# A change to a kernel

A Trainium2 kernel in raw Bass. Each change is traced through the code before it is run; then its result is given, and at the end why.

## The inputs

From the reference program:

~~~python
D_MODEL = 1024
BATCH = 1
SEQ = 512
DEPTH = 2
N_META = 16
N_A_LAYERS = DEPTH // 2
N_B_LAYERS = DEPTH - N_A_LAYERS
CONV_WIDTH = 31
HEAD_DIM = 64
N_HEADS = D_MODEL // HEAD_DIM
N_KV_HEADS = 4
Q_PER_KV = N_HEADS // N_KV_HEADS
WINDOW = 128
BLOCK = 128
D_FF = -(-8 * D_MODEL // (3 * 256)) * 256
NORM_EPS = 1e-6
NEG_INF = -1e30
kernel_name = "yoco_conformer_swa_sink_hybrid"
_drawn_inputs = setup_inputs
def setup_inputs(seed: int = 0) -> dict:
    key = jax.random.key(seed)
    ks = jax.random.split(key, 21)
    out_scale = (2 * DEPTH) ** -0.5
    kvd = 2 * N_KV_HEADS * HEAD_DIM
    qd = N_HEADS * HEAD_DIM
    def nrm(k, shape, scale):
        return jax.random.normal(k, shape, jnp.float32) * scale
    def gain(k, shape):
        return 1.0 + nrm(k, shape, 0.02)
    return {
        "x": nrm(ks[0], (BATCH, SEQ, D_MODEL), 1.0),
        "meta_tokens": nrm(ks[1], (N_META, D_MODEL), 1.0),
        "norm_mix": gain(ks[2], (DEPTH, D_MODEL)),
        "norm_ffn": gain(ks[3], (DEPTH, D_MODEL)),
        "conv_w_in": nrm(ks[4], (N_A_LAYERS, D_MODEL, 2 * D_MODEL), D_MODEL ** -0.5),
        "conv_b_in": nrm(ks[5], (N_A_LAYERS, 2 * D_MODEL), 0.02),
        "conv_dw": nrm(ks[6], (N_A_LAYERS, CONV_WIDTH, D_MODEL), CONV_WIDTH ** -0.5),
        "conv_ln_g": gain(ks[7], (N_A_LAYERS, D_MODEL)),
        "conv_ln_b": nrm(ks[8], (N_A_LAYERS, D_MODEL), 0.02),
        "conv_w_out": nrm(ks[9], (N_A_LAYERS, D_MODEL, D_MODEL), D_MODEL ** -0.5 * out_scale),
        "conv_b_out": nrm(ks[10], (N_A_LAYERS, D_MODEL), 0.02),
        "kv_norm": gain(ks[11], (D_MODEL,)),
        "w_kv": nrm(ks[12], (D_MODEL, kvd), D_MODEL ** -0.5),
        "k_norm": gain(ks[13], (HEAD_DIM,)),
        "w_q": nrm(ks[14], (N_B_LAYERS, D_MODEL, qd), D_MODEL ** -0.5),
        "q_norm": gain(ks[15], (N_B_LAYERS, HEAD_DIM)),
        "attn_sinks": nrm(ks[16], (N_B_LAYERS, N_HEADS), 0.5),
        "w_o": nrm(ks[17], (N_B_LAYERS, qd, D_MODEL), qd ** -0.5 * out_scale),
        "ffn_w_gate": nrm(ks[18], (DEPTH, D_MODEL, D_FF), D_MODEL ** -0.5),
        "ffn_w_up": nrm(ks[19], (DEPTH, D_MODEL, D_FF), D_MODEL ** -0.5),
        "ffn_w_down": nrm(ks[20], (DEPTH, D_FF, D_MODEL), D_FF ** -0.5 * out_scale),
    }
def setup_inputs(seed=0):
    import zlib
    import numpy as np
    out = dict(_drawn_inputs(seed))
    spreads = {}
    factors = {'norm_mix': 7.891,
     'norm_ffn': 5.262,
     'conv_b_in': 7.614,
     'conv_ln_g': 7.497,
     'conv_ln_b': 8.0,
     'kv_norm': 8.0,
     'k_norm': 8.0,
     'q_norm': 8.0,
     'attn_sinks': 8.0}
    for name, (base, spread) in spreads.items():
        noise = np.random.default_rng([zlib.crc32(name.encode()), seed]).standard_normal(out[name].shape)
        drawn = base * np.exp(spread * noise) if base else spread * noise
        out[name] = __import__('jax').numpy.asarray(drawn.astype(out[name].dtype))
    for name, factor in factors.items():
        out[name] = (out[name] * factor).astype(out[name].dtype)
    return out
~~~

## The kernel

This version passes the check below. Parts that the changes do not touch are left out, as marked.

~~~python
from contextlib import ExitStack
import concourse.bass as bass
from concourse import mybir
F32 = mybir.dt.float32
F32R = mybir.dt.float32r
ACT = mybir.ActivationFunctionType
ALU = mybir.AluOpType
AX_X = mybir.AxisListType.X
P = 128
EPS = 1e-6
# ... lines 11 to 17 stand in the diff
                 conv_w_out, conv_b_out, kv_norm, w_kv, k_norm, w_q, q_norm, attn_sinks, w_o,
                 ffn_w_gate, ffn_w_up, ffn_w_down, out):
    _, SEQ, D = x.shape
    META = meta_tokens.shape[0]
    T = META + SEQ
    KT = D // P
    HALF = T // 2
    TILES = SEQ // P
    TAPS = conv_dw.shape[1]
    PAD = TAPS - 1
    DVE_TAPS = TAPS - PE_TAPS
    DH = k_norm.shape[0]
    HEADS = attn_sinks.shape[1]
    GROUPS = w_kv.shape[1] // (2 * DH)
    PER = HEADS // GROUPS
    PAIRS = GROUPS // 2
    KV = GROUPS * DH
# ... lines 35 to 41 left out
    Q_GU, Q_DN = [[0, 0], [0, 0]], [[0, 0], [0, 0]]
    for s in range(2):
        Q_GU[0][s] = q; q += 2 * FH[s] // SLOTS
        Q_DN[0][s] = q; q += 2 * KT // SLOTS
    Q_KV = q; q += 1
    Q_Q = q; q += KT // SLOTS
    Q_O = q; q += KT // SLOTS
    for s in range(2):
        Q_GU[1][s] = q; q += 2 * FH[s] // SLOTS
        Q_DN[1][s] = q; q += 2 * KT // SLOTS
# ... lines 52 to 56 left out
    for L in range(2):
# ... lines 58 to 63 left out
    R_MIX0, R_MEAN, R_VAR, R_FFN0, R_MIX1, R_FFN1 = range(6)
# ... lines 65 to 67 left out
    rows = {}
    at = 0
    for name, n in (("mix0", KT), ("mix1", KT), ("ffn0", KT), ("ffn1", KT), ("b_in", 2 * KT), ("ln_g", KT),
                    ("ln_b", KT), ("b_out", KT), ("kv", KT)):
        rows[name] = at
        at += n
# ... lines 74 to 79 stand in the diff
        def sb(name, shape, dt, where=ctx):
            return where.enter_context(nc.sbuf_tensor(name, shape, dt))
        def sem(name):
            return ctx.enter_context(nc.semaphore(name))
        h = sb("h", [P, KT, T], F32)
        act_hi = sb("act_hi", [P, KT, T], F32R)
# ... lines 86 to 89 left out
        tmp = sb("tmp", [P, 4, T], F32)
        sq = sb("sq", [P, 2, T], F32)
        acc = sb("acc", [P, T], F32)
        rb = sb("rb", [P, T], F32)
# ... lines 94 to 101 stand in the diff
        gq = sb("gq", [P, DH], F32)
        gqk = sb("gqk", [P, DH], F32)
        st = sb("st", [P, 5, 5], F32)
        diag = tmp[:, 2:4, :].rearrange("p a t -> p (a t)")[:, 0:5 * P].rearrange("p (t n) -> p t n", t=5)
# ... lines 106 to 152 stand in the diff
        landed = [sem(f"landed{c}") for c in range(SLOTS)]
        landed2 = [sem(f"landed_second_half{c}") for c in range(SLOTS)]
        hi_done, lo_done, used = sem("w_hi_done"), sem("w_lo_done"), sem("w_used")
        consts, zeroed = sem("consts"), sem("acc_zeroed")
        turned, turned_out = sem("turned"), sem("turned_out")
        dw_split = sem("dw_split")
        sq_done, acc_added = sem("sq_done"), sem("acc_added")
        ahi_done, alo_done = sem("act_hi_done"), sem("act_lo_done")
# ... lines 161 to 166 left out
        cc_done, ln_mul, ln_silu, lnhi_done, lnlo_done = (sem("cc_done"), sem("ln_mul"), sem("ln_silu"),
                                                         sem("ln_hi_done"), sem("ln_lo_done"))
        silu_done, p_done, hidhi_done, hidlo_done = (sem("silu_done"), sem("hid_product"), sem("hid_hi_done"),
                                                     sem("hid_lo_done"))
# ... lines 171 to 183 stand in the diff
        tmp2k = tmp[:, :, :].rearrange("p a t -> p (a t)")[:, 0:(1 + TILES) * KV]
# ... lines 185 to 187 left out
        def slot_bank(o):
            return 2 * (o % 2)
        def pair_view(bank, cols=None):
# ... lines 191 to 193 left out
        def quad_loop(eng, start, count, body):
            body(start, True)
# ... lines 196 to 201 stand in the diff
            return sum(1 for s in STEPS[:r] if s > 1)
        @block.sync
        def _(sp):
# ... lines 205 to 232 left out
                def dn(qd, first):
                    for c in range(SLOTS):
                        col = col_of((qd - Q_DN[L][s]) * 2 + c // 2)
                        k0 = f0 + (c % 2) * PARTS[s]
                        load(qd, c, down[:, k0:k0 + PARTS[s], bass.ds(col, P)], PARTS[s])
# ... lines 238 to 266 left out
        def _(act):
# ... lines 268 to 290 left out
            def square(r, k, src, ready, count):
                act.wait_ge(ready, count)
                if not (isinstance(k, int) and k < 2):
                    act.wait_ge(acc_added, 8 * r + k - 1)
                return act.activation(sq[:, k_par[0], :], src, ACT.Square).then_inc(sq_done, 1)
            k_par = [0]
            def prep(r, k, gain, ready, count):
                k_par[0] = k % 2
                square(r, k, h[:, k, :], ready, count)
                act.activation(act_hi[:, k, :], h[:, k, :], ACT.Copy,
                               scale=par[:, rows[gain] + k:rows[gain] + k + 1]).then_inc(ahi_done, 1)
            def stat_sqrt(r):
                act.wait_ge(st_step, steps_before(r) + 1)
                act.activation(st[:, 1, :], st[:, 0, :], ACT.Sqrt).then_inc(st_sqrt, 1)
            for c in range(LAG_HI):
# ... lines 306 to 313 stand in the diff
                    ct = (qd - Q_IN) * 2 + e
                    hi(qd, 2 * e + LAG_HI)
# ... lines 316 to 343 left out
            def ffn(L, s, gain, round_):
# ... lines 345 to 365 left out
                def dn(qd, first):
                    for e in range(2):
# ... lines 368 to 370 left out
                        if s == 1 and L == 0:
# ... lines 372 to 374 left out
                            act.activation(sq[:, e, :], h[:, bass.ds(m, 1), :].rearrange("p a t -> p (a t)"),
# ... lines 376 to 396 stand in the diff
            ffn(0, 1, "mix1", R_MIX1)
            hi(Q_KV, LAG_HI)
            for t in range(1 + TILES):
# ... lines 400 to 405 left out
                else:
# ... lines 407 to 409 left out
                    act.activation(v_hi[:, t - 1, :], ps[:, 4 + (t - 1) % 2, KV:2 * KV], ACT.Copy,
                                   scale=st[:, 4, t - 1:t]).then_inc(vhi_done, 1)
            act.wait_ge(used, n_of(Q_KV, SLOTS))
            act.activation(v_hi[:, TILES, :], ps[:, 4 + TILES % 2, KV:2 * KV], ACT.Copy,
                           scale=st[:, 4, TILES:TILES + 1]).then_inc(vhi_done, 1)
            for c in range(LAG_HI):
                hi(Q_Q, c)
            act.wait_ge(kx_done, 1 + TILES)
            act.activation(tmp2k, kx[:, :, :].rearrange("p t n -> p (t n)"), ACT.Square).then_inc(ksq_done, 1)
# ... lines 419 to 442 stand in the diff
                act.activation(smx[:, w, 5, :], smx[:, w, 4, :], ACT.Exp).then_inc(p_exp, 1)
# ... lines 444 to 480 stand in the diff
                prep(R_FFN1, m, "ffn1", slot_free, O_O + m + 1)
# ... lines 482 to 484 left out
            for e in range(2):
# ... lines 486 to 497 stand in the diff
                               pattern=[[-1, P]], channel_multiplier=1).then_inc(consts, 1)
            pool.affine_select(out=blk2[:, :], in_=blk2[:, :], compare_op=ALU.is_ge, fill=0.0, base=0,
                               pattern=[[-DH, 2]], channel_multiplier=1).then_inc(consts, 1)
# ... lines 501 to 509 stand in the diff
                qd, c = (qd + c // SLOTS, c % SLOTS)
                if isinstance(qd, int) and qd >= QUADS:
                    return
                pool.wait_ge(hi_done, n_of(qd, c) + 1)
                pool.tensor_tensor(w_lo[:, c, :], raw[:, c, :], w_hi[:, c, :].bitcast(F32), ALU.subtract)\
                    .then_inc(lo_done, 1)
# ... lines 516 to 559 left out
            def ffn(L, s, round_):
                N = T if L == 0 else SEQ
# ... lines 562 to 574 left out
                def dn(qd, first):
                    for e in range(2):
                        m = (qd - Q_DN[L][s]) * 2 + e
                        lo(qd, 2 * e + LAG_LO)
                        lo(qd, 2 * e + 1 + LAG_LO)
                        if L == 0 and s == 1:
                            add(round_, m, sq[:, e, :], sq_done, 8 * SQ0[round_] + m + 1)
# ... lines 582 to 589 left out
            ffn(0, 1, R_MIX1)
# ... lines 591 to 598 stand in the diff
            ffn(1, 0, None)
            ffn(1, 1, None)
        @block.vector
        def _(dve):
# ... lines 603 to 618 left out
            def prep(r, k, gain):
                dve.wait_ge(ahi_done, 8 * PREP[r] + k + 1)
                dve.scalar_tensor_tensor(out=act_lo[:, k, :], in0=h[:, k, :],
                                         scalar=par[:, rows[gain] + k:rows[gain] + k + 1],
                                         in1=act_hi[:, k, :].bitcast(F32), op0=ALU.mult, op1=ALU.subtract)\
                   .then_inc(alo_done, 1)
# ... lines 625 to 635 left out
            def stats(r):
# ... lines 637 to 653 left out
                dve.tensor_copy(rb[:, 0:META], ps[:, 6, P:P + META]).then_inc(rb_done, 1)
                dve.tensor_copy(rb[:, META:T], ps[:, 7, :]).then_inc(rb_done, 1)
# ... lines 656 to 662 stand in the diff
                for e in range(2):
# ... lines 664 to 803 left out
            def kv_out(t):
                src = ps[:, 4 + t % 2, :]
                dve.wait_ge(vhi_done, t + 1)
# ... lines 807 to 812 stand in the diff
            kv_low(0)
# ... lines 814 to 821 left out
# ... lines 822 to 835 stand in the diff
            dve.wait_ge(k_step, 1)
            dve.tensor_scalar(rk[:, 0, :], rk[:, 3, :], 1.0 / DH, EPS, ALU.mult, ALU.add).then_inc(k_step, 1)
# ... lines 838 to 842 left out
            dve.tensor_tensor(k3, k3, rk[:, 4, :].unsqueeze(2).broadcast_to([P, NG, DH]), ALU.mult)\
               .then_inc(k_step, 1)
            dve.wait_ge(k_step, 8)
# ... lines 846 to 865 stand in the diff
                dve.tensor_scalar(rqs[:, a].rearrange("p r i b -> p (r i b)"), rq[:, 4, :], DH ** -0.5, None,
                                  ALU.mult).then_inc(rq_step, 1)
# ... lines 868 to 887 stand in the diff
                dve.wait_ge(m_step, 4 * u + 1)
                dve.tensor_tensor(smx[:, w, 2, :], smx[:, w, 1, :], sink, ALU.max).then_inc(m_step, 1)
                dve.wait_ge(m_step, 4 * u + 2)
# ... lines 891 to 948 stand in the diff
            for m in range(KT):
                dve.wait_ge(used, n_of(Q_O, m) + 1)
# ... lines 951 to 957 left out
# ... lines 958 to 964 stand in the diff
# ... lines 965 to 983 left out
            def three(outs, lhs, rhs_hi, rhs_lo, first, last):
                passes = ((lhs[0], rhs_hi), (lhs[0], rhs_lo), (lhs[1], rhs_hi))
                for n, (wt, rhs) in enumerate(passes):
                    for o_, r_ in zip(outs, rhs):
                        mm = pe.matmul(o_, wt, r_, start=first and n == 0, stop=last and n == 2)
                return mm
# ... lines 990 to 1081 left out
                def dn(qd, first):
                    for e in range(2):
                        m = (qd - Q_DN[L][s]) * 2 + e
                        for part in range(2):
                            product(qd, 2 * e + part, O_DN[L][s] + m, 2 * e, (hid_hi, hid_lo), PARTS[s],
                                    part * PARTS[s], wide, part == 0, part == 1,
                                    hidlo_done if first and e == 0 else None, G0[L][s], hid_cols)
                        if L == 1 and s == 1 and not (first and e == 0):
                            turn(qd, e - 1)
# ... lines 1091 to 1116 left out
            def q_product(j):
                c = j % 4
                pe.wait_ge(lo_done, n_of(Q_Q, j) + 1)
                if j == 0:
# ... lines 1121 to 1213 stand in the diff
# ... lines 1214 to 1216 left out
def kernel(**inputs):
# ... lines 1218 to 1222 left out
    for name in _INS:
        a = np.ascontiguousarray(inputs[name])
        arrays[f"in_{name}"] = a
        args.append(nc.dram_tensor(f"in_{name}", a.shape, mybir.dt.from_np(a.dtype), kind="ExternalInput").ap())
# ... lines 1227 to 1230 left out
~~~

## The check

Each version is built for the chip and then run in the instruction-level simulator with its race detector on. The run must end, and the outputs must be finite and agree with the reference within bounds. A version can fail by a data race, a semaphore race, a deadlock, NaN or inf, wrong values, a read of memory that it has not written, or a refusal by the build. The simulator fills memory that was never written with NaN and refuses most reads of bytes that still belong to an earlier tile.

## Change 1, to the kernel above

~~~diff
--- before.py
+++ after.py
@@ -11,7 +11,7 @@
 NEG = -1e30
 SLOTS = 4
 WIDE = 1024
-PE_TAPS = 8
+PE_TAPS = 10
 LAG_HI = 3
 LAG_LO = 2
 def trunk_kernel(nc, x, meta_tokens, norm_mix, norm_ffn, conv_w_in, conv_b_in, conv_dw, conv_ln_g, conv_ln_b,
@@ -74,6 +74,13 @@
     NROWS = at
     units = [(a, b, i) for a in range(PAIRS) for b in range(2) for i in range(TILES)]
     NU = len(units)
+    S_BANKS = [0, 1, 3]
+    KEYS = 4 * P + 2 * META
+    TILE_AT = [0, P + META, 2 * P + META, 3 * P + 2 * META]
+    META_AT = [P, 3 * P + META]
+    WINDOW_AT = [0, 0, P, 2 * P + META]
+    ORDER = [(None, 0, P), (0, P + META, P), (META, META + P, 0), (0, P + META, P)]
+    CONSTS = 13
     QJ = PAIRS * PER
     ctx = ExitStack()
     with ctx:
@@ -94,8 +101,8 @@
         ident = sb("ident", [P, P], F32)
         ones = sb("ones", [P, P], F32)
         blk2 = sb("blk2", [P, 2], F32)
-        mask = sb("mask", [P, META + 2 * P], F32)
-        mask0 = sb("mask0", [P, META + P], F32)
+        mask_a = sb("mask_a", [P, 2 * P + 2 * META], F32)
+        mask_b = sb("mask_b", [P, META + 2 * P], F32)
         par = sb("par", [P, NROWS], F32)
         sinks = sb("sinks", [P, HEADS], F32)
         gk = sb("gk", [P, DH], F32)
@@ -106,47 +113,52 @@
         rk = sb("rk", [P, 5, (1 + TILES) * GROUPS], F32)
         rq = sb("rq", [P, 5, 2 * PER * TILES], F32)
         rqs = sb("rqs", [P, PAIRS, PER, TILES, 2], F32)
-        smx = sb("smx", [P, 2, 8, PER], F32)
-        sden = sb("sden", [P, 2, PER], F32)
+        smx = sb("smx", [P, 3, 8, PER], F32)
+        sden = sb("sden", [P, 3, PER], F32)
+        qss = sb("qss", [P, 2 * PER * TILES], F32)
         with ExitStack() as region:
+            conv = sb("conv", [P, KT, T], F32, region)
             dw = sb("dw", [P, KT, 32], F32, region)
             dw_hi = sb("dw_hi", [P, KT, 32], F32R, region)
             dw_lo = sb("dw_lo", [P, KT, 32], F32R, region)
             apad = sb("apad", [P, PAD + T], F32, region)
-            a_hi = sb("a_hi", [P, 2, PAD + T], F32R, region)
-            a_lo = sb("a_lo", [P, 2, PAD + T], F32R, region)
-            ca = sb("ca", [P, T], F32, region)
-            cb = sb("cb", [P, T], F32, region)
-            dg_hi = sb("dg_hi", [P, 2, PE_TAPS, P], F32R, region)
-            dg_lo = sb("dg_lo", [P, 2, PE_TAPS, P], F32R, region)
             with ExitStack() as early:
                 x_tok = sb("x_tok", [P, TILES, D], F32, early)
                 meta_tok = sb("meta_tok", [META, D], F32, early)
                 par_rows = sb("par_rows", [NROWS, P], F32, early)
                 dw_rows = sb("dw_rows", [TAPS, D], F32, early)
-            conv = sb("conv", [P, KT, T], F32, region)
+            with ExitStack() as early:
+                a_hi = sb("a_hi", [P, 2, PAD + T], F32R, early)
+                a_lo = sb("a_lo", [P, 2, PAD + T], F32R, early)
+                ca = sb("ca", [P, T], F32, early)
+                cb = sb("cb", [P, T], F32, early)
+                dg_hi = sb("dg_hi", [P, 2, PE_TAPS, P], F32R, early)
+                dg_lo = sb("dg_lo", [P, 2, PE_TAPS, P], F32R, early)
             ln_hi = sb("ln_hi", [P, KT, T], F32R, region)
             ln_lo = sb("ln_lo", [P, KT, T], F32R, region)
         with ExitStack() as region:
             hid_hi = sb("hid_hi", [P, FH[0], T], F32R, region)
             hid_lo = sb("hid_lo", [P, FH[0], T], F32R, region)
         with ExitStack() as region:
-            q_hi = sb("q_hi", [P, QJ, SEQ], F32R, region)
-            q_lo = sb("q_lo", [P, QJ, SEQ], F32R, region)
-            kt_hi = sb("kt_hi", [P, PAIRS, T], F32R, region)
-            kt_lo = sb("kt_lo", [P, PAIRS, T], F32R, region)
+            q1 = sb("q1", [P, PER, SEQ], F32, region)
+            kt = sb("kt", [P, PAIRS, KEYS], F32, region)
             v_hi = sb("v_hi", [P, 1 + TILES, KV], F32R, region)
             v_lo = sb("v_lo", [P, 1 + TILES, KV], F32R, region)
+            v_meta = sb("v_meta", [P, KV], F32, region)
+            with ExitStack() as early:
+                q0 = sb("q0", [P, PER, SEQ], F32, early)
+            o1_lo = sb("o1_lo", [P, PER, SEQ], F32R, region)
             with ExitStack() as early:
                 kx = sb("kx", [P, 1 + TILES, KV], F32, early)
                 kva_hi = sb("kva_hi", [P, 2, KT, P], F32R, early)
                 kva_lo = sb("kva_lo", [P, 2, KT, P], F32R, early)
                 kva = sb("kva", [P, 2, KT, P], F32, early)
-            s_sb = sb("s_sb", [P, 2, PER, META + 2 * P], F32, region)
-            pt_hi = sb("pt_hi", [P, 3, PER * P], F32R, region)
-            pt_lo = sb("pt_lo", [P, 3, PER * P], F32R, region)
-            o_hi = sb("o_hi", [P, PER, SEQ], F32R, region)
-            o_lo = sb("o_lo", [P, PER, SEQ], F32R, region)
+            s_sb = sb("s_sb", [P, 3, PER, META + 2 * P], F32, region)
+            pt_hi = sb("pt_hi", [P, 2, 2, PER * P], F32R, region)
+            pt_lo = sb("pt_lo", [P, 2, 2, PER * P], F32R, region)
+            o0_hi = sb("o0_hi", [P, PER, SEQ], F32R, region)
+            o0_lo = sb("o0_lo", [P, PER, SEQ], F32R, region)
+            o1_hi = sb("o1_hi", [P, PER, SEQ], F32R, region)
         ps = ctx.enter_context(nc.psum_tensor("ps", [P, 8, 512], F32))
         par_in, sink_in, dwr_in = sem("par_in"), sem("sink_in"), sem("dwr_in")
         x_in = [sem(f"x_in{i}") for i in range(1 + TILES)]
@@ -171,13 +183,13 @@
         kva_done, kvahi_done, kvalo_done, kv_ready = sem("kva_done"), sem("kva_hi"), sem("kva_lo"), sem("kv_ready")
         vhi_done, kx_done, ksq_done, k_step, k_sqrt = (sem("v_hi_done"), sem("kx_done"), sem("ksq_done"),
                                                       sem("k_step"), sem("k_sqrt"))
-        kt_ready, kthi_done, ktlo_done = sem("kt_ready"), sem("kt_hi_done"), sem("kt_lo_done")
-        q_out, qsq_done, qhi_done, qlo_done, qss_ready = (sem("q_out"), sem("qsq_done"), sem("q_hi_done"),
-                                                         sem("q_lo_done"), sem("q_sums"))
+        kt_ready, kt_done = sem("kt_ready"), sem("kt_done")
+        q_out, qsq_done, qss_ready, qss_read = sem("q_out"), sem("qsq_done"), sem("q_sums"), sem("q_sums_read")
         rq_step, rq_sqrt = sem("rq_step"), sem("rq_sqrt")
         s_ready, s_read, m_step, p_exp, p_step, p_norm = (sem("s_ready"), sem("s_read"), sem("m_step"), sem("p_exp"),
                                                          sem("p_step"), sem("p_norm"))
-        pt_ready, pthi_done, ptlo_done, pv_ready = sem("pt_ready"), sem("pt_hi_done"), sem("pt_lo_done"), sem("pv_ready")
+        pt_ready, ptm_done, pthi_done, ptlo_done, pv_ready = (sem("pt_ready"), sem("pt_meta_done"), sem("pt_hi_done"),
+                                                             sem("pt_lo_done"), sem("pv_ready"))
         ohi_done, olo_done = sem("o_hi_done"), sem("o_lo_done")
         outT_ready, out_sb, out_sent = sem("out_turned"), sem("out_copied"), [sem("out_sent0"), sem("out_sent1")]
         v_low, gqk_done = sem("v_low_done"), sem("gqk_done")
@@ -196,6 +208,13 @@
             if count > 1:
                 with eng.Fori(start + 1, start + count) as qd:
                     body(qd, False)
+        blocks_before = [0]
+        for _, _, i_ in units:
+            blocks_before.append(blocks_before[-1] + (1 if i_ == 0 else 2))
+        def keys_of(i):
+            return META + (P if i == 0 else 2 * P)
+        def q_of(a):
+            return (q0, q1)[a]
         def steps_before(r):
             return sum(STEPS[:r])
         def sqrts_before(r):
@@ -306,8 +325,13 @@
                 hi(0, c)
             act.wait_ge(turned_out, 2)
             act.activation(dw_hi[:, :, 0:TAPS], dw[:, :, 0:TAPS], ACT.Copy).then_inc(dw_split, 1)
+            act.wait_ge(turned_out, 2 + 1 + 2 * TILES)
             for k in range(KT):
-                prep(R_MIX0, k, "mix0", turned_out, 2 + 1 + 2 * TILES)
+                act.activation(act_hi[:, k, :], h[:, k, :], ACT.Copy,
+                               scale=par[:, rows["mix0"] + k:rows["mix0"] + k + 1]).then_inc(ahi_done, 1)
+            for k in range(KT):
+                k_par[0] = k % 2
+                square(R_MIX0, k, h[:, k, :], turned_out, 2 + 1 + 2 * TILES)
             stat_sqrt(R_MIX0)
             def conv_in(qd, first):
                 for e in range(2):
@@ -376,21 +400,23 @@
                                            ACT.Square).then_inc(sq_done, 1)
                             act.activation(act_hi[:, bass.ds(m, 1), :], h[:, bass.ds(m, 1), :], ACT.Copy,
                                            scale=par[:, bass.ds(rows[gain] + m, 1)]).then_inc(ahi_done, 1)
-                        if s == 1 and L == 1:
-                            act.wait_ge(outT_ready, m + 1)
-                            if not first:
-                                act.wait_ge(out_sent[e], 16 * ((qd - Q_DN[L][s])))
-                            act.activation(tmp[:, 2 + e, 0:SEQ], ps[:, 4 + e, :], ACT.Copy).then_inc(out_sb, 1)
-                            act.wait_ge(out_sb, m + 1)
-                            act.dma_start(out[0].rearrange("(i p) d -> p i d", p=P)[:, :, bass.ds(m * P, P)],
-                                          tmp[:, 2 + e, 0:SEQ].rearrange("p (i n) -> p i n", i=TILES))\
-                               .then_inc(out_sent[e], 16)
+                        if s == 1 and L == 1 and not (first and e == 0):
+                            send(qd, e - 1, first)
+                def send(qd, e, first):
+                    m = (qd - Q_DN[L][s]) * 2 + e
+                    z = e % 2
+                    act.wait_ge(outT_ready, m + 1)
+                    if not (isinstance(m, int) and m < 2):
+                        act.wait_ge(out_sent[z], 16 * (m // 2))
+                    act.activation(tmp[:, 2 + z, 0:SEQ], ps[:, 4 + z, :], ACT.Copy).then_inc(out_sb, 1)
+                    act.wait_ge(out_sb, m + 1)
+                    act.dma_start(out[0].rearrange("(i p) d -> p i d", p=P)[:, :, bass.ds(m * P, P)],
+                                  tmp[:, 2 + z, 0:SEQ].rearrange("p (i n) -> p i n", i=TILES))\
+                       .then_inc(out_sent[z], 16)
                 if L == 1 and s == 1:
-                    body_count = KT // 2
-                    dn(Q_DN[L][s], True)
-                    with act.Fori(Q_DN[L][s] + 1, Q_DN[L][s] + body_count - 1) as qd:
-                        dn(qd, False)
-                    dn(Q_DN[L][s] + body_count - 1, False)
+                    for qd in range(Q_DN[L][s], Q_DN[L][s] + KT // 2):
+                        dn(qd, qd == Q_DN[L][s])
+                    send(Q_DN[L][s] + KT // 2 - 1, 1, False)
                 else:
                     quad_loop(act, Q_DN[L][s], KT // 2, dn)
             ffn(0, 0, None, None)
@@ -419,24 +445,21 @@
             act.wait_ge(k_step, 2)
             act.activation(rk[:, 1, :], rk[:, 0, :], ACT.Sqrt).then_inc(k_sqrt, 1)
             def q_tile(j):
-                if j + LAG_HI < 2 * KT:
-                    hi(Q_Q, j + LAG_HI)
+                hi(Q_Q, j + LAG_HI)
                 act.wait_ge(q_out, j + 1)
                 if j == 0:
                     act.wait_ge(k_step, 1)
                 if j >= 2:
                     act.wait_ge(qss_ready, j - 1)
-                act.activation(tmp[:, 2 + j % 2, 0:SEQ], tmp[:, j % 2, 0:SEQ], ACT.Square).then_inc(qsq_done, 1)
-                act.activation(q_hi[:, j, :], tmp[:, j % 2, 0:SEQ], ACT.Copy).then_inc(qhi_done, 1)
+                act.activation(tmp[:, 2 + j % 2, 0:SEQ], q_of(j // PER)[:, j % PER, :], ACT.Square)\
+                   .then_inc(qsq_done, 1)
             def q_sqrt(a):
                 act.wait_ge(rq_step, 7 * a + 1)
                 act.activation(rq[:, 1, :], rq[:, 0, :], ACT.Sqrt).then_inc(rq_sqrt, 1)
             def exps(u):
                 a, b, i = units[u]
-                n = META + P * (1 if i == 0 else 2)
-                w = u % 2
+                n, w = keys_of(i), u % 3
                 act.wait_ge(m_step, 4 * (u + 1))
-                act.wait_ge(s_read, 4 * (u + 1))
                 for r in range(PER):
                     act.activation(s_sb[:, w, r, 0:n], s_sb[:, w, r, 0:n], ACT.Exp, bias=smx[:, w, 3, r:r + 1],
                                    scale=rqs[:, a, r, i, b:b + 1], accum_out=smx[:, w, 6, r:r + 1]).then_inc(p_exp, 1)
@@ -444,37 +467,34 @@
             def pt_high(u):
                 a, b, i = units[u]
                 act.wait_ge(pt_ready, u + 1)
-                if u >= 1:
-                    act.wait_ge(pv_ready, u)
-                act.activation(pt_hi[0:META, 0, :], ps[0:META, 6, :], ACT.Copy).then_inc(pthi_done, 1)
+                if u >= 2:
+                    act.wait_ge(pv_ready, u - 1)
+                act.activation(pt_hi[:, u % 2, 1, :], ps[:, 5, :], ACT.Copy).then_inc(pthi_done, 1)
                 if i > 0:
-                    act.activation(pt_hi[:, 1, :], ps[:, 4, :], ACT.Copy).then_inc(pthi_done, 1)
-                act.activation(pt_hi[:, 2, :], ps[:, 5, :], ACT.Copy).then_inc(pthi_done, 1)
+                    act.activation(pt_hi[:, u % 2, 0, :], ps[:, 4, :], ACT.Copy).then_inc(pthi_done, 1)
+                act.activation(sq[0:META, u % 2, 0:PER * P], ps[0:META, 6, :], ACT.Copy).then_inc(ptm_done, 1)
             def o_high(u):
                 a, b, i = units[u]
                 rowsel = slice(b * DH, (b + 1) * DH)
                 act.wait_ge(pv_ready, u + 1)
-                dst = (o_hi, q_hi)[a]
-                act.activation(dst[rowsel, 0:PER, i * P:(i + 1) * P],
+                act.activation((o0_hi, o1_hi)[a][rowsel, :, i * P:(i + 1) * P],
                                ps[rowsel, 7, :].rearrange("p (r n) -> p r n", r=PER), ACT.Copy).then_inc(ohi_done, 1)
             for j in range(PER):
                 q_tile(j)
-            act.wait_ge(kt_ready, 1)
-            for a in range(PAIRS):
-                act.activation(kt_hi[:, a, META:T], ps[:, 4 + a, :], ACT.Copy).then_inc(kthi_done, 1)
-                act.activation(kt_hi[:, a, 0:META], ps[:, 6, a * P:a * P + META], ACT.Copy).then_inc(kthi_done, 1)
             q_sqrt(0)
             exps(0)
+            exps(1)
             for u in range(NU):
-                if u + 1 == NU // 2:
+                pt_high(u)
+                if u + 2 == NU // 2:
+                    q_tile(QJ - 1)
                     q_sqrt(1)
-                pt_high(u)
-                if u + 1 < NU:
-                    exps(u + 1)
-                if u < NU // 2 and u % 2 == 0:
-                    q_tile(PER + u // 2)
+                if u + 2 < NU:
+                    exps(u + 2)
                 if u >= 1:
                     o_high(u - 1)
+                if u < NU // 2 - 2 and u % 2 == 0:
+                    q_tile(PER + u // 2)
             o_high(NU - 1)
             for m in range(KT):
                 hi(Q_O, m + LAG_HI)
@@ -486,12 +506,11 @@
                 act.wait_ge(out_sent[e], 16 * (KT // 2))
         @block.gpsimd
         def _(pool):
-            NC = 9
             pool.memset(ident[:, :], 0.0).then_inc(consts, 1)
             pool.memset(ones[:, :], 1.0).then_inc(consts, 1)
             pool.memset(blk2[:, :], 1.0).then_inc(consts, 1)
-            pool.memset(mask[:, :], 0.0).then_inc(consts, 1)
-            pool.memset(mask0[:, :], 0.0).then_inc(consts, 1)
+            pool.memset(mask_a[:, :], 0.0).then_inc(consts, 1)
+            pool.memset(mask_b[:, :], 0.0).then_inc(consts, 1)
             pool.memset(apad[:, 0:PAD], 0.0).then_inc(consts, 1)
             pool.wait_ge(consts, 6)
             pool.affine_select(out=ident[:, :], in_=ident[:, :], compare_op=ALU.not_equal, fill=1.0, base=0,
@@ -501,9 +520,10 @@
             pool.wait_ge(consts, 8)
             pool.affine_select(out=blk2[:, :], in_=blk2[:, :], compare_op=ALU.is_ge, fill=0.0, base=DH - 1,
                                pattern=[[DH, 2]], channel_multiplier=-1).then_inc(consts, 1)
-            pool.affine_select(out=mask[:, META:META + P], in_=mask[:, META:META + P], compare_op=ALU.is_ge, fill=NEG,
-                               base=-1, pattern=[[1, P]], channel_multiplier=-1).then_inc(consts, 1)
-            for m_, at_ in ((mask, META + P), (mask0, META)):
+            for m_, at_ in ((mask_a, 0), (mask_b, META)):
+                pool.affine_select(out=m_[:, at_:at_ + P], in_=m_[:, at_:at_ + P], compare_op=ALU.is_ge, fill=NEG,
+                                   base=-1, pattern=[[1, P]], channel_multiplier=-1).then_inc(consts, 1)
+            for m_, at_ in ((mask_a, P + META), (mask_b, META + P)):
                 pool.affine_select(out=m_[:, at_:at_ + P], in_=m_[:, at_:at_ + P], compare_op=ALU.is_ge, fill=NEG,
                                    base=0, pattern=[[-1, P]], channel_multiplier=1).then_inc(consts, 1)
             def lo(qd, c):
@@ -591,8 +611,17 @@
             zero(R_FFN1)
             for c in range(LAG_LO, SLOTS):
                 lo(Q_KV, c)
-            for j in range(KT + LAG_LO):
+            for j in range(PER + LAG_LO):
                 lo(Q_Q, j)
+            for u in range(NU):
+                a, b, i = units[u]
+                n, w = keys_of(i), u % 3
+                if u % 2 == 0 and u < NU // 2:
+                    lo(Q_Q, PER + LAG_LO + u // 2)
+                pool.wait_ge(p_step, 2 * (u + 1))
+                pool.tensor_tensor(s_sb[:, w, :, 0:n], s_sb[:, w, :, 0:n],
+                                   smx[:, w, 7, :].unsqueeze(2).broadcast_to([P, PER, n]), ALU.mult)\
+                    .then_inc(p_norm, 1)
             for m in range(KT):
                 lo(Q_O, m + LAG_LO)
                 add_square(R_FFN1, m)
@@ -656,7 +685,7 @@
                 dve.wait_ge(rb_done, 2 * (r + 1))
             for k in range(KT):
                 prep(R_MIX0, k, "mix0")
-            dve.wait_ge(consts, 12)
+            dve.wait_ge(consts, CONSTS)
             stats(R_MIX0)
             rb2 = two(rb[:, :])
             def conv_in(qd, first):
@@ -807,6 +836,9 @@
                 dve.scalar_tensor_tensor(out=v_lo[:, t, :], in0=src[:, KV:2 * KV], scalar=st[:, 4, t:t + 1],
                                          in1=v_hi[:, t, :].bitcast(F32), op0=ALU.mult, op1=ALU.subtract)\
                    .then_inc(v_low, 1)
+                if t == 0:
+                    dve.tensor_scalar(v_meta[0:META, :], src[0:META, KV:2 * KV], st[0:META, 4, 0:1], None, ALU.mult)\
+                       .then_inc(v_low, 1)
                 dve.tensor_scalar(kx[:, t, :], src[:, 0:KV], st[:, 4, t:t + 1], None, ALU.mult).then_inc(kx_done, 1)
             kv_in(0)
             kv_in(1)
@@ -822,14 +854,14 @@
             dve.tensor_tensor(gqk[:, :], gk[:, :], gq[:, :], ALU.mult).then_inc(gqk_done, 1)
             def q_scale(j):
                 dve.wait_ge(used, n_of(Q_Q, j) + 1)
-                if j >= 2:
-                    dve.wait_ge(qlo_done, j - 1)
-                    dve.wait_ge(qsq_done, j - 1)
-                dve.tensor_tensor(tmp[:, j % 2, 0:SEQ], ps[:, 2, :], rb[:, META:T], ALU.mult).then_inc(q_out, 1)
-            def q_low(j):
-                dve.wait_ge(qhi_done, j + 1)
-                dve.tensor_tensor(q_lo[:, j, :], tmp[:, j % 2, 0:SEQ], q_hi[:, j, :].bitcast(F32), ALU.subtract)\
-                   .then_inc(qlo_done, 1)
+                dve.tensor_tensor(q_of(j // PER)[:, j % PER, :], ps[:, 2, :], rb[:, META:T], ALU.mult)\
+                   .then_inc(q_out, 1)
+            def q_sums(j):
+                dve.wait_ge(qss_ready, j + 1)
+                if j == PER:
+                    dve.wait_ge(rq_step, 1)
+                n = 2 * TILES
+                dve.tensor_copy(qss[:, (j % PER) * n:(j % PER + 1) * n], ps[:, 2, 0:n]).then_inc(qss_read, 1)
             dve.wait_ge(ksq_done, 1)
             dve.tensor_reduce(rk[:, 3, :], tmp2k.rearrange("p (t d) -> p t d", d=DH), AX_X, ALU.add)\
                .then_inc(k_step, 1)
@@ -846,20 +878,20 @@
             dve.wait_ge(gqk_done, 1)
             dve.tensor_tensor(k3, k3, gqk[:, :].unsqueeze(1).broadcast_to([P, NG, DH]), ALU.mult)\
                .then_inc(k_step, 1)
-            q_low(0)
+            q_sums(0)
             for j in range(1, PER):
                 q_scale(j)
-                q_low(j)
+                q_sums(j)
+            dve.wait_ge(kt_ready, 1)
             for a in range(PAIRS):
-                for w, (dst, src) in enumerate(((slice(META, T), ps[:, 4 + a, :]),
-                                                (slice(0, META), ps[:, 6, a * P:a * P + META]))):
-                    dve.wait_ge(kthi_done, 2 * a + 1 if w == 0 else 2 * PAIRS)
-                    dve.tensor_tensor(kt_lo[:, a, dst], src, kt_hi[:, a, dst].bitcast(F32), ALU.subtract)\
-                       .then_inc(ktlo_done, 1)
+                for i in range(TILES):
+                    dve.tensor_copy(kt[:, a, TILE_AT[i]:TILE_AT[i] + P], ps[:, 4 + a, i * P:(i + 1) * P])\
+                       .then_inc(kt_done, 1)
+                for at_ in META_AT:
+                    dve.tensor_copy(kt[:, a, at_:at_ + META], ps[:, 6, a * P:a * P + META]).then_inc(kt_done, 1)
             def q_norms(a):
-                dve.wait_ge(qss_ready, PER * (a + 1))
-                dve.tensor_scalar(rq[:, 0, :], ps[:, 3, 0:2 * PER * TILES], 1.0 / DH, EPS, ALU.mult, ALU.add)\
-                   .then_inc(rq_step, 1)
+                dve.wait_ge(qss_read, PER * (a + 1))
+                dve.tensor_scalar(rq[:, 0, :], qss[:, :], 1.0 / DH, EPS, ALU.mult, ALU.add).then_inc(rq_step, 1)
                 newton(None, rq_step, 7 * a + 1, rq_sqrt, a + 1, rq[:, 0, :], rq[:, 1, :], rq[:, 2, :], rq[:, 3, :],
                        rq[:, 4, :])
                 dve.wait_ge(rq_step, 7 * a + 6)
@@ -868,20 +900,19 @@
                 dve.wait_ge(rq_step, 7 * (a + 1))
             def scores(u):
                 a, b, i = units[u]
-                w = u % 2
-                n = META + P * (1 if i == 0 else 2)
-                if u >= 2:
-                    dve.wait_ge(pt_ready, u - 1)
-                    dve.wait_ge(p_step, 2 * (u - 1))
+                w, n, z = u % 3, keys_of(i), ORDER[i][2]
+                m_ = {0: mask_a[:, P + META:2 * P + 2 * META], 2: mask_b[:, :]}.get(i, mask_a[:, 0:2 * P + META])
+                if u >= 3:
+                    dve.wait_ge(pt_ready, u - 2)
                 for r in range(PER):
-                    dve.wait_ge(s_ready, 4 * u + r + 1)
-                    dve.tensor_tensor_reduce(out=s_sb[:, w, r, 0:n], in0=ps[:, r % 2, 0:n],
-                                             in1=(mask0 if i == 0 else mask)[:, 0:n], scale=1.0, scalar=-3.0e38,
+                    dve.wait_ge(s_ready, PER * u + r + 1)
+                    dve.tensor_tensor_reduce(out=s_sb[:, w, r, 0:n], in0=ps[:, S_BANKS[(PER * u + r) % 3], 0:n],
+                                             in1=m_, scale=1.0, scalar=-3.0e38,
                                              op0=ALU.add, op1=ALU.max, accum_out=smx[:, w, 0, r:r + 1])\
                        .then_inc(s_read, 1)
             def maxima(u):
                 a, b, i = units[u]
-                w = u % 2
+                w = u % 3
                 sink = sinks[:, (2 * a + b) * PER:(2 * a + b + 1) * PER]
                 dve.wait_ge(s_read, 4 * (u + 1))
                 dve.tensor_tensor(smx[:, w, 1, :], smx[:, w, 0, :], rqs[:, a, :, i, b], ALU.mult).then_inc(m_step, 1)
@@ -891,58 +922,51 @@
                 dve.tensor_scalar(smx[:, w, 3, :], smx[:, w, 2, :], -1.0, None, ALU.mult).then_inc(m_step, 1)
                 dve.wait_ge(m_step, 4 * u + 3)
                 dve.tensor_tensor(smx[:, w, 4, :], smx[:, w, 3, :], sink, ALU.add).then_inc(m_step, 1)
-            def normalise(u):
-                a, b, i = units[u]
-                w = u % 2
-                n = META + P * (1 if i == 0 else 2)
+            def denominators(u):
+                w = u % 3
                 dve.wait_ge(p_exp, 5 * (u + 1))
+                if u >= 3:
+                    dve.wait_ge(p_norm, u - 2)
                 dve.tensor_tensor(sden[:, w, :], smx[:, w, 6, :], smx[:, w, 5, :], ALU.add).then_inc(p_step, 1)
                 dve.wait_ge(p_step, 2 * u + 1)
                 dve.reciprocal(smx[:, w, 7, :], sden[:, w, :]).then_inc(p_step, 1)
-                dve.wait_ge(p_step, 2 * u + 2)
-                dve.tensor_tensor(s_sb[:, w, :, 0:n], s_sb[:, w, :, 0:n],
-                                  smx[:, w, 7, :].unsqueeze(2).broadcast_to([P, PER, n]), ALU.mult)\
-                   .then_inc(p_norm, 1)
-            before = [0]
-            for a, b, i in units:
-                before.append(before[-1] + (2 if i == 0 else 3))
             def pt_low(u):
                 a, b, i = units[u]
-                n = before[u]
-                dve.wait_ge(pthi_done, n + 1)
-                dve.tensor_tensor(pt_lo[0:META, 0, :], ps[0:META, 6, :], pt_hi[0:META, 0, :].bitcast(F32),
-                                  ALU.subtract).then_inc(ptlo_done, 1)
-                if i > 0:
+                n = blocks_before[u]
+                for z in (1, 0)[:1 if i == 0 else 2]:
                     n += 1
-                    dve.wait_ge(pthi_done, n + 1)
-                    dve.tensor_tensor(pt_lo[:, 1, :], ps[:, 4, :], pt_hi[:, 1, :].bitcast(F32), ALU.subtract)\
-                       .then_inc(ptlo_done, 1)
-                dve.wait_ge(pthi_done, n + 2)
-                dve.tensor_tensor(pt_lo[:, 2, :], ps[:, 5, :], pt_hi[:, 2, :].bitcast(F32), ALU.subtract)\
-                   .then_inc(ptlo_done, 1)
+                    dve.wait_ge(pthi_done, n)
+                    dve.tensor_tensor(pt_lo[:, u % 2, z, :], ps[:, 4 + z, :], pt_hi[:, u % 2, z, :].bitcast(F32),
+                                      ALU.subtract).then_inc(ptlo_done, 1)
             def o_low(u):
                 a, b, i = units[u]
                 rowsel = slice(b * DH, (b + 1) * DH)
-                hi_, lo_ = ((o_hi, o_lo), (q_hi, q_lo))[a]
+                hi_, lo_ = ((o0_hi, o0_lo), (o1_hi, o1_lo))[a]
                 dve.wait_ge(ohi_done, u + 1)
-                dve.tensor_tensor(lo_[rowsel, 0:PER, i * P:(i + 1) * P],
+                dve.tensor_tensor(lo_[rowsel, :, i * P:(i + 1) * P],
                                   ps[rowsel, 7, :].rearrange("p (r n) -> p r n", r=PER),
-                                  hi_[rowsel, 0:PER, i * P:(i + 1) * P].bitcast(F32), ALU.subtract)\
+                                  hi_[rowsel, :, i * P:(i + 1) * P].bitcast(F32), ALU.subtract)\
                    .then_inc(olo_done, 1)
             q_norms(0)
-            scores(0)
-            maxima(0)
+            for u in range(2):
+                scores(u)
+                maxima(u)
+            denominators(0)
             for u in range(NU):
-                normalise(u)
                 if u + 1 < NU:
-                    if u + 1 == NU // 2:
-                        q_norms(1)
-                    scores(u + 1)
-                    maxima(u + 1)
+                    denominators(u + 1)
+                if u < NU // 2 and u % 2 == 0 and u >= 2:
+                    q_sums(PER + u // 2 - 1)
+                if u + 2 == NU // 2:
+                    q_scale(QJ - 1)
+                    q_sums(QJ - 1)
+                    q_norms(1)
+                if u + 2 < NU:
+                    scores(u + 2)
+                    maxima(u + 2)
                 pt_low(u)
-                if u < NU // 2 and u % 2 == 0:
+                if u < NU // 2 - 2 and u % 2 == 0:
                     q_scale(PER + u // 2)
-                    q_low(PER + u // 2)
                 if u >= 1:
                     o_low(u - 1)
             o_low(NU - 1)
@@ -958,7 +982,7 @@
             ffn(1, 1, None, None)
         @block.tensor
         def _(pe):
-            pe.wait_ge(consts, 12)
+            pe.wait_ge(consts, CONSTS)
             pe.wait_ge(par_in, 16 * 9)
             pe.transpose(ps[:, 4, 0:NROWS], par_rows[:, :], ident[0:NROWS, 0:NROWS]).then_inc(turned, 1)
             pe.wait_ge(dwr_in, 16)
@@ -1121,93 +1145,92 @@
                     pe.wait_ge(slot_free, O_O)
                     pe.wait_ge(alo_done, 8 * (PREP[R_MIX1] + 1))
                 else:
-                    pe.wait_ge(q_out, j)
+                    pe.wait_ge(qss_read, j)
                 for k in range(KT):
                     mm = three([ps[:, 2, :]], chunk(c, k), cols(act_hi, k, False), cols(act_lo, k, False), k == 0,
                                k == KT - 1)
                 mm.then_inc(used, 1)
             def q_sums(j):
                 pe.wait_ge(qsq_done, j + 1)
-                if j == PER:
-                    pe.wait_ge(rq_step, 1)
                 for i in range(TILES):
-                    at_ = ((j % PER) * TILES + i) * 2
-                    mm = pe.matmul(ps[:, 3, at_:at_ + 2], tmp[:, 2 + j % 2, i * P:(i + 1) * P], blk2[:, :],
+                    at_ = i * 2
+                    mm = pe.matmul(ps[:, 2, at_:at_ + 2], tmp[:, 2 + j % 2, i * P:(i + 1) * P], blk2[:, :],
                                    start=True, stop=True)
                 mm.then_inc(qss_ready, 1)
+            def turn_keys():
+                pe.wait_ge(k_step, 9)
+                for a in range(PAIRS):
+                    for i in range(TILES):
+                        pe.transpose(ps[:, 4 + a, i * P:(i + 1) * P], kx[:, 1 + i, a * P:(a + 1) * P], ident[:, :])
+                for a in range(PAIRS):
+                    t = pe.transpose(ps[:, 6, a * P:(a + 1) * P], kx[:, 0, a * P:(a + 1) * P], ident[:, :])
+                t.then_inc(kt_ready, 1)
             for j in range(PER):
                 q_product(j)
-                if j >= 1:
-                    q_sums(j - 1)
-            q_sums(PER - 1)
-            pe.wait_ge(k_step, 9)
-            for a in range(PAIRS):
-                for i in range(TILES):
-                    pe.transpose(ps[:, 4 + a, i * P:(i + 1) * P], kx[:, 1 + i, a * P:(a + 1) * P], ident[:, :])
-            for a in range(PAIRS):
-                t = pe.transpose(ps[:, 6, a * P:(a + 1) * P], kx[:, 0, a * P:(a + 1) * P], ident[:, :])
-            t.then_inc(kt_ready, 1)
-            pe.wait_ge(ktlo_done, 2 * PAIRS)
+                if j == PER - 1:
+                    turn_keys()
+                q_sums(j)
+            pe.wait_ge(kt_done, PAIRS * (TILES + 2))
             def scores(u):
                 a, b, i = units[u]
                 half = slice(b * DH, (b + 1) * DH)
                 if b == 0 and i == 0:
-                    pe.wait_ge(qlo_done, PER * (a + 1))
-                n = META + P * (1 if i == 0 else 2)
-                parts = [(0, n, 0)] if i < 2 else [(0, META, 0), (META, n, (i - 1) * P)]
+                    pe.wait_ge(q_out, PER * (a + 1))
+                n, at_ = keys_of(i), WINDOW_AT[i]
                 for r in range(PER):
-                    if 4 * u + r >= 2:
-                        pe.wait_ge(s_read, 4 * u + r - 1)
-                    j = a * PER + r
-                    for f, t, shift in parts:
-                        lhs = [q_[half, j, i * P:(i + 1) * P] for q_ in (q_hi, q_lo)]
-                        rhs = [k_[half, a, f + shift:t + shift] for k_ in (kt_hi, kt_lo)]
-                        mm = three([ps[:, r % 2, f:t]], lhs, [rhs[0]], [rhs[1]], True, True)
-                    mm.then_inc(s_ready, 1)
+                    s_ = PER * u + r
+                    if s_ >= 3:
+                        pe.wait_ge(s_read, s_ - 2)
+                    pe.matmul(ps[:, S_BANKS[s_ % 3], 0:n], q_of(a)[half, r, i * P:(i + 1) * P],
+                              kt[half, a, at_:at_ + n], start=True, stop=True).then_inc(s_ready, 1)
             def turn_p(u):
                 a, b, i = units[u]
-                w = u % 2
+                before_, this_, meta_ = ORDER[i]
                 pe.wait_ge(p_norm, u + 1)
                 if u >= 1:
-                    pe.wait_ge(ptlo_done, before_pe[u])
-                n = META + P * (1 if i == 0 else 2)
-                for r in range(PER):
-                    pe.transpose(ps[0:META, 6, r * P:(r + 1) * P], s_sb[:, w, r, 0:META], ident[:, :])
-                    if i > 0:
-                        pe.transpose(ps[:, 4, r * P:(r + 1) * P], s_sb[:, w, r, META:META + P], ident[:, :])
-                    t = pe.transpose(ps[:, 5, r * P:(r + 1) * P], s_sb[:, w, r, n - P:n], ident[:, :])
+                    pe.wait_ge(ptlo_done, blocks_before[u])
+                    pe.wait_ge(ptm_done, u)
+                for bank, at_, n in ((5, this_, P), (4, before_, P), (6, meta_, META)):
+                    if at_ is None:
+                        continue
+                    for r in range(PER):
+                        t = pe.transpose(ps[0:n, bank, r * P:(r + 1) * P], s_sb[:, u % 3, r, at_:at_ + n],
+                                         ident[:, :])
                 t.then_inc(pt_ready, 1)
-            before_pe = [0]
-            for a, b, i in units:
-                before_pe.append(before_pe[-1] + (2 if i == 0 else 3))
             def values(u):
                 a, b, i = units[u]
-                pe.wait_ge(ptlo_done, before_pe[u + 1])
+                pair = slice(a * P, (a + 1) * P)
+                pe.wait_ge(ptm_done, u + 1)
+                pe.wait_ge(ptlo_done, blocks_before[u + 1])
                 if u >= 1:
                     pe.wait_ge(olo_done, u)
-                parts = [(slice(0, META), 0, 0)] + ([(slice(0, P), 1, i)] if i > 0 else []) + [(slice(0, P), 2, i + 1)]
-                for n, (rr, z, t) in enumerate(parts):
-                    lhs = [v_[rr, t, a * P:(a + 1) * P] for v_ in (v_hi, v_lo)]
-                    mm = three([ps[:, 7, :]], lhs, [pt_hi[rr, z, :]], [pt_lo[rr, z, :]], n == 0, n == len(parts) - 1)
-                mm.then_inc(pv_ready, 1)
+                for n, (z, t) in enumerate([(1, i + 1), (0, i)][:1 if i == 0 else 2]):
+                    three([ps[:, 7, :]], [v_[:, t, pair] for v_ in (v_hi, v_lo)], [pt_hi[:, u % 2, z, :]],
+                          [pt_lo[:, u % 2, z, :]], n == 0, False)
+                pe.matmul(ps[:, 7, :], v_meta[0:META, pair], sq[0:META, u % 2, 0:PER * P], start=False, stop=True)\
+                  .then_inc(pv_ready, 1)
             scores(0)
+            scores(1)
             for u in range(NU):
-                if u < NU // 2 and u % 2 == 0:
+                turn_p(u)
+                if u < NU // 2 - 2 and u % 2 == 0:
                     q_product(PER + u // 2)
-                if u < NU // 2 and u % 2 == 1:
-                    q_sums(PER + u // 2)
-                if u + 1 < NU:
-                    scores(u + 1)
+                if u + 2 < NU:
+                    if u + 2 == NU // 2:
+                        q_product(QJ - 1)
+                        q_sums(QJ - 1)
+                    scores(u + 2)
                 if u >= 1:
                     values(u - 1)
-                turn_p(u)
+                if u < NU // 2 - 2 and u % 2 == 1:
+                    q_sums(PER + u // 2)
             values(NU - 1)
             def o_cols(t, k, wide):
-                src = {id(o_hi): (o_hi, q_hi), id(o_lo): (o_lo, q_lo)}[id(t)]
+                src = (o0_hi, o1_hi) if t is o0_hi else (o0_lo, o1_lo)
                 return [src[k // PER][:, k % PER, :]]
             pe.wait_ge(olo_done, NU)
             for m in range(KT):
-                product(Q_O + m // 4, m % 4, O_O + m, slot_bank(O_O + m), (o_hi, o_lo), KT, 0, False, True, True,
+                product(Q_O + m // 4, m % 4, O_O + m, slot_bank(O_O + m), (o0_hi, o0_lo), KT, 0, False, True, True,
                         None, 0, o_cols)
             ffn(1, 0, R_FFN1)
             ffn(1, 1, R_FFN1)
~~~

### Trace

1. Hunks in order.
- `PE_TAPS` goes 8 to 10.
- New tables: `S_BANKS`, `KEYS`, `TILE_AT`, `META_AT`, `WINDOW_AT`, `ORDER`, `CONSTS`.
- `mask`/`mask0` become `mask_a`/`mask_b`.
- `smx` and `sden` get three slots, and `qss` is new.
- `conv` moves first; the `a_*`, `ca`/`cb` and `dg_*` buffers now share bytes with `x_tok` and `ln_hi`/`ln_lo`.
- The attention region becomes F32 `q0`, `q1`, `kt`, `v_meta`, with `o1_lo` over `q0`.
- Semaphores `kt_done`, `qss_read` and `ptm_done` appear.
- ACT: `R_MIX0` prep is split, `send` lags by one tile, and `q_tile`, `exps` and `pt_high` are reordered.
- Pool: the mask build changes, the `lo` calls are spread out, and normalisation arrives.
- DVE: `v_meta`, `q_sums`, key copies and `denominators`.
- PE: q sums in bank 2, one F32 score matmul per head, a lookahead of two units, and an F32 meta matmul.

2. Space. The old attention region is 32768 + 8448 + 10240 + 8704 + 12288 + 16384 = 88832 bytes. The new one is 8192 + 4352 + 10240 + 1024 + 8192 + 13056 + 16384 + 24576 = 86016. Fixed growth is 576 (masks) + 128 + 16 + 128 = 848. The conv region shrinks from 85528 to 22200 + 33792 = 55992. The peak falls below that of the passing version.

3. Early aliasing. `x_tok` now lies under `a_hi`, `ca` and part of `dg_hi`. ACT and DVE reach `conv_in` after `turned_out` at 2+1+2*TILES and after `stats(R_MIX0)`, so the transposes have been read out. The writer of `dg_hi` and its tap counts are in left-out lines. `DVE_TAPS` goes 23 to 21, still odd, so a `ca`/`cb` alternation keeps its parity. `ln_hi` over `dg_hi` is written only after statistics that need every conv tile.

4. Constants. Six memsets, ident and blk2 give 8, blk2 again gives 9, and four mask selects give 13, which equals `CONSTS = 13`. The selects write disjoint bytes after `wait_ge(consts, 6)`.

5. Key layout. Tile 0 is at 0, meta at 128, tile 1 at 144, tile 2 at 272, meta at 400, tile 3 at 416, ending at 544 = `KEYS`. The windows are:
- i=0: 0..144, tile 0 and meta.
- i=1: 0..272, tile 0, meta and tile 1.
- i=2: 128..400, meta, tile 1 and tile 2.
- i=3: 272..544, tile 2, meta and tile 3.

`ORDER` gives (None,0,128), (0,144,128), (16,144,0), (0,144,128), which match. The masks match as well: `mask_a[144:288]` is causal then zeros, `mask_a[0:272]` is previous, zeros, causal, and `mask_b` is zeros, previous, causal. All of `kt` is written by 2*(4+2) = 12 copies, and PE waits for 12.

6. Bank 2, shared by product and sums. Could sums overwrite an unread product? PE sums wait `qsq_done` j+1, ACT's square waits `q_out` j+1, and that increment comes from the DVE read. The next product waits `qss_read` j. The four `start=True` matmuls use separate columns; the Trainium skill's PSUM page says a first matmul clears bits, not data, and nothing accumulates later. `qss` slices (j%4)*8 cover 32 columns in r, i, b order. At j=4 DVE waits `rq_step` 1, after `q_norms(0)` read `qss`.

7. Score banks. Score s uses bank [0,1,3][s%3] and waits `s_read` s-2, which counts the read of s-3. Operands are F32 on both sides, with 64 partitions at the same start and at most 272 columns. For u>=3, DVE waits `pt_ready` u-2 before rewriting `s_sb` slot u%3, so unit u-3 has been transposed. That chain also covers Pool's reading of `smx[...,7]` and ACT's reading of `smx[...,3]`. ACT's dropped `s_read` wait is implied by `m_step`, since `maxima` waited for it. `sden` is guarded by `p_norm` u-2.

8. Probability blocks. `blocks_before` is 0,1,3,5,7,8... ACT writes block 1 then block 0, and DVE walks `(1, 0)` with the same count. Block 0 is neither written nor read for i=0. ACT rewrites slot u%2 after `pv_ready` u-1, meaning values(u-2) finished; this covers `pt_hi` and the meta copy in `sq`, and `pt_lo` through `pthi_done`. Bank 6 is guarded by `ptm_done` u, banks 4 and 5 by `ptlo_done`. DVE reads a bank only after ACT's read of it, so those two do not collide. `sq` was last read by Pool for `R_MIX1`, before the statistics; its next rewrite waits `slot_free` in the O phase.

9. The value group. The F32R matmuls start bank 7 and the F32 meta matmul ends the group with `start=False`, on the same partitions and columns, so it accumulates. `v_meta` is written in `kv_out(0)` for rows 0..15, the rows read.

10. `v_low` now has an extra increment at t=0. Could a wait be met a tile early? No printed line waits on `v_low`. `kx_done` still follows each tile's bank reads on DVE's FIFO queue. Any wait in left-out lines is not visible; this stays a residual risk.

11. Deadlock, u=0. PE turn_p(0) needs `p_norm` 1, from Pool after denominators(0), which needs exps(0). PE then runs q_product(4) (`qss_read` 4, chunk 4 lo from the prelude) and scores(2). DVE: denominators(1), scores(2), pt_low(0), q_scale(4). ACT: pt_high(0), exps(2), q_tile(4). All advance.

12. Middle, u=2. Pool's lo of chunk 7 needs hi of chunk 7, issued by q_tile(4) in ACT's u=0. q_product(5) needs `qss_read` 5, from DVE q_sums(4), whose PE sums end u=1. PE scores(4) follows. At u=6, PE product 7 needs `qss_read` 7; DVE q_sums(6) precedes q_scale(7), and PE sums(6) ran at u=5. ACT runs q_tile(7), then q_sqrt(1), before exps(8), and DVE runs q_norms(1) before scores(8). No cycle. The last trip ends with values(15), o_high(15), o_low(15).

13. Weight counts. Pool lo covers 0..5, then 6, 7, 8, 9, and `Q_O` continues at 2. ACT hi covers 0..10, and `Q_O` continues at 3. Both join exactly.

14. Region aliases. `o1_lo` over `q0` is first written at o_low(8), after scores(7) read `q0` and, through its `qsq_done` chain, after the squares. `s_sb` over `kx` and part of `kva_hi` is written after `s_ready`, which follows the key transposes. Values and key tiles over `hid_*` come after DVE's final residual adds.

15. Output. send(qd, -1) gives odd m and z=1; for m=3 the wait is 16, one earlier send on that slot. m runs 0..7, the last by the explicit call, so each slot reaches 64. PE's `turn` lags by the same one tile.

16. Split prep. `act_hi` tiles come first, the squares after; Pool's `acc_added` wait still trails by two. `k_par[0]` is set before each square.

17. Weighing. No printed line yields a fault. The riskiest new access is the bank 2 reuse by PE's q sums, closed by `pe.wait_ge(qsq_done, j + 1)` and `pe.wait_ge(qss_read, j)`. Doubt remains over the unseen diagonal code for ten taps and any unseen wait on `v_low`. The forecast is that the version passes.

Verdict before the run: it passes the check (chance of passing: 80 in 100).

### Result

The version passed the check.

## Why change 1 passed

A near version deadlocked:

~~~text
DeadlockException: Deadlock detected!
simulate(): machine quiescent with 71 timeline(s) still parked — deadlock:
  core 0 I-1334: parked on SemWait { wait: SyncWait { sync_type: semaphore, id: 172, ant_name: Some("m_step"), wait_mode: sem_ge_imm, wait_value: Some(16), wait_reg: None }, receive_overhead_ns: 8 }
  core 0 I-2425: parked on SemWait { wait: SyncWait { sync_type: semaphore, id: 116, ant_name: Some("w_hi_done"), wait_mode: sem_ge_imm, wait_value: Some(112), wait_reg: None }, receive_overhead_ns: 35 }
[cut]
~~~

From that version to this one:

~~~diff
--- before.py
+++ after.py
@@ -487,6 +487,4 @@
             for u in range(NU):
                 pt_high(u)
-                if u < NU // 2 and u % 2 == 0 and u >= 2:
-                    q_tile(PER + u // 2 - 1)
                 if u + 2 == NU // 2:
                     q_tile(QJ - 1)
@@ -496,4 +494,6 @@
                 if u >= 1:
                     o_high(u - 1)
+                if u < NU // 2 - 2 and u % 2 == 0:
+                    q_tile(PER + u // 2)
             o_high(NU - 1)
             for m in range(KT):
@@ -1216,6 +1216,4 @@
                 if u < NU // 2 - 2 and u % 2 == 0:
                     q_product(PER + u // 2)
-                if u < NU // 2 and u % 2 == 1 and u < NU // 2 - 2:
-                    q_sums(PER + u // 2)
                 if u + 2 < NU:
                     if u + 2 == NU // 2:
@@ -1225,4 +1223,6 @@
                 if u >= 1:
                     values(u - 1)
+                if u < NU // 2 - 2 and u % 2 == 1:
+                    q_sums(PER + u // 2)
             values(NU - 1)
             def o_cols(t, k, wide):
~~~

The easiest place to break was the order of the interleaved q work. PE's `q_sums(4)` waits `qsq_done` 5, which ACT's `q_tile(4)` increments. The printed `q_tile` placement in ACT, after `exps(u + 2)` and `o_high(u - 1)` under `u < NU // 2 - 2 and u % 2 == 0`, issues it in the trip u=0. Its inputs, product 4 and `q_scale(4)`, are also issued at u=0. PE's `q_sums(4)` comes at u=1, after `scores(3)` and `values(0)`.

The near version issued `q_tile(4)` only at u=2, behind `exps(3)` and `pt_high(2)`, while PE put `q_sums(4)` before `scores(3)`. `exps(3)` waits `m_step` 4*(3+1) = 16, exactly the parked wait of I-1334. `maxima(3)` needs `scores(3)`, which stood behind `q_sums(4)`: a cycle. The `w_hi_done` 112 wait of I-2425 is likely Pool's `lo` of chunk 7, whose `hi` sits in the same `q_tile(4)`.

Moving only the PE call would not have helped (not run): `pt_high(2)` needs `turn_p(2)`, which follows `q_sums(4)` on PE. The rule comes from the code: each engine's printed order holds back later waits and increments. The PSUM page calls the ScalarE, VectorE and GpSimdE queues strict FIFO and has matmuls start and complete in program order.

The trace in hindsight. The forecast was right. Steps 11 and 12 decided it: they followed `q_tile(4)` at u=0, PE's sums at u=1 and Pool's chunk 7, the links that the near version broke. The recounts agree: 88832, 86016, 848, 55992, 13 constants, 12 key copies, `lo` chunks 0..9 and `hi` chunks 0..10. No step that the forecast rests on is found false; step 16 words one point loosely, since the `acc_added` wait that trails by two stands in ACT's `square`. Step 3 rested on left-out code for the ten-tap diagonals and step 10 on unseen waits on `v_low`; the simulator pass settles both for the check only, not for the chip.

To carry over. When side work is interleaved into a lookahead loop on several engines, write the first trips of each queue side by side and check that every producer is issued before any wait on its own queue that depends on the consumer's queue moving past its wait.
